# A change to a kernel

A Trainium2 kernel in raw Bass. Each change is traced through the code before it is run; then its result is given, and at the end why.

## The inputs

From the reference program:

~~~python
D_MODEL = 1024
BATCH = 1
SEQ = 1024
DEPTH = 2
DEC_BATCH = 8
DEC_SEQ = 4
PAST_LEN = 512
PAGE_SIZE = 128
F32 = jnp.float32
N_EVEN = (DEPTH + 1) // 2
N_ODD = DEPTH // 2
HEAD_DIM = 64
ROT_DIM = HEAD_DIM // 4
ROPE_THETA = 500000.0
SCALE = HEAD_DIM ** -0.5
Q_BLOCK = 128
A_HEADS = D_MODEL // (2 * HEAD_DIM)
A_KV_HEADS = 2
A_GROUP = A_HEADS // A_KV_HEADS
A_Q = A_HEADS * HEAD_DIM
A_KV = 2 * A_KV_HEADS * HEAD_DIM
A_GATE = 3 * A_HEADS
CMP_BLOCK = 32
CMP_STRIDE = 16
CMP_RATIO = CMP_BLOCK // CMP_STRIDE
SEL_BLOCK = 64
SEL_TOPN = 16
WINDOW = 512
B_DK = 128
B_DV = 128
B_HEADS = D_MODEL // (2 * B_DV)
B_W = B_HEADS * B_DK
B_V = B_HEADS * B_DV
B_CHUNK = 64
C_WINDOWS = (2, 4, 8, 16)
C_GROUPS = len(C_WINDOWS)
C_WIDTH = D_MODEL // 2
C_GDIM = C_WIDTH // C_GROUPS
POOL_BUF = max(C_WINDOWS) - 1
D_HEADS = D_MODEL // (2 * HEAD_DIM)
D_KV_HEADS = 2
D_GROUP = D_HEADS // D_KV_HEADS
D_Q = D_HEADS * HEAD_DIM
D_KV = 2 * D_KV_HEADS * HEAD_DIM
IDX_HEADS = 4
NEG = -1e30
~~~

The reference program's inputs, by name, type and shape:

~~~text
x_prompt: float32 [1, 1024, 1024]
x_sample: float32 [8, 4, 1024]
cache_a_cmp: float32 [1, 40, 128, 2, 2, 64]
cache_a_slc: float32 [1, 40, 128, 2, 2, 64]
state_a_win: float32 [1, 8, 512, 2, 2, 64]
state_b: float32 [1, 8, 4, 128, 128]
cache_d_kv: float32 [1, 40, 128, 2, 2, 64]
cache_d_idx: float32 [1, 40, 128, 64]
state_c: float32 [1, 8, 15, 512]
page_table: int32 [8, 4]
w_in_even: float32 [1, 1024, 3352]
w_out_even: float32 [1, 1024, 1024]
cmp_pe: float32 [1, 2, 32, 64]
cmp_w1: float32 [1, 2, 2048, 64]
cmp_w2: float32 [1, 2, 64, 64]
b_lb: float32 [1, 512]
b_gain: float32 [1, 128]
w_in_odd: float32 [1, 1024, 1604]
w_out_odd: float32 [1, 1024, 1024]
pool_w: float32 [1, 4, 128, 128]
pool_b: float32 [1, 512]
pool_scale: float32 [1, 512]
ffn_w1: float32 [2, 1024, 2816]
ffn_w3: float32 [2, 1024, 2816]
ffn_w2: float32 [2, 2816, 1024]
ln1_g: float32 [2, 1024]
ln1_b: float32 [2, 1024]
ln2_g: float32 [2, 1024]
ln2_b: float32 [2, 1024]
~~~

## The kernel

This version passes the check below. Parts that the changes do not touch are left out, as marked.

~~~python
from contextlib import ExitStack
import numpy as np
import concourse.bass as bass
from concourse import mybir
F32 = mybir.dt.float32
I32 = mybir.dt.int32
U32 = mybir.dt.uint32
F32R = mybir.dt.float32r
ALU = mybir.AluOpType
ACT = mybir.ActivationFunctionType
AX = mybir.AxisListType
P = 128
D_MODEL = 1024
SEQ = 1024
DEC_BATCH, DEC_SEQ, PAST = 8, 4, 512
NEW = DEC_BATCH * DEC_SEQ
T = SEQ + NEW
NCH = 3
CH = T // NCH
KT = D_MODEL // P
NT = SEQ // P
HD = 64
ROT = HD // 4
HEADS, KV_HEADS = 8, 2
GROUP = HEADS // KV_HEADS
SCALE = HD ** -0.5
# ... lines 27 to 29 left out
WINDOW = 512
CMP_BLOCK, CMP_STRIDE = 32, 16
NCP = SEQ // CMP_STRIDE - 1
NCS = (PAST + DEC_SEQ) // CMP_STRIDE - 1
B_HEADS = 4
C_WINDOWS = (2, 4, 8, 16)
POOL_BUF = 15
IDX_HEADS, IDX_DIM = 4, 64
TOPK_P, TOPK_S = 256, (PAST + DEC_SEQ) // 4
# ... lines 39 to 43 left out
KEYS_S = PAST + NEW
ROWS_S = DEC_BATCH * HEADS * DEC_SEQ
RT = ROWS_S // P
# ... lines 47 to 50 left out
N_ROPE_E, N_ROPE_O = 6, 8
# ... lines 52 to 55 left out
        self.eng, self.sem, self.n = eng, sem, 0
# ... lines 57 to 60 left out
class Stage:
    used = []
    def __init__(self, nc, name):
        self.nc, self.name, self.ctx = nc, name, ExitStack()
    def __enter__(self):
        self.ctx.__enter__()
        return self
    def __exit__(self, *a):
        return self.ctx.__exit__(*a)
    def sb(self, name, shape, dt=F32):
        return self.ctx.enter_context(self.nc.sbuf_tensor(f"{self.name}_{name}", shape, dt))
    def ps(self, name, shape, dt=F32):
        return self.ctx.enter_context(self.nc.psum_tensor(f"{self.name}_{name}", shape, dt))
    def sem(self, name):
        self.used.append(self.nc.alloc_semaphore(f"{self.name}_{name}"))
        return self.used[-1]
    def slots(self, name, n=2):
        return [self.sem(f"{name}{u}") for u in range(n)]
def free_semaphores(nc):
    nc.clear_and_free_semaphores(Stage.used)
    Stage.used.clear()
    nc.all_engine_barrier()
class Inputs:
    def __init__(self, nc, k):
        self.k = k
        self.x_loaded = [nc.alloc_semaphore(f"x_loaded{n}") for n in range(KT // 2)]
        self.consts, self.copied = nc.alloc_semaphore("consts"), nc.alloc_semaphore("rows_copied")
    def fetch_x(self, eng):
        for n, loaded in enumerate(self.x_loaded):
            eng.dma_start(self.k.xT[:, 2 * n:2 * n + 2], self.k.d["xT"][:, 2 * n:2 * n + 2]).then_inc(loaded, 16)
    def wait_x(self, eng, n):
        eng.wait_ge(self.x_loaded[n // 2], 16)
    def fetch_rest(self, eng):
        k = self.k
        for dst, src in ((k.ident, "c_ident"), (k.mean_w, "c_mean"), (k.lnp, "ln")):
            eng.dma_start(dst[:], k.d[src]).then_inc(self.consts, 16)
        eng.dma_start(k.d["win_s_old"], k.d["win"][:, DEC_SEQ:WINDOW]).then_inc(self.copied, 16)
        eng.dma_start(k.d["c_s_old"], k.d["c_old"]).then_inc(self.copied, 16)
        eng.wait_ge(self.consts, 48)
        eng.wait_ge(self.copied, 32)
class Split:
    def __init__(self, st, name, shape):
        self.high, self.low = st.sb(name + "_high", shape, F32R), st.sb(name + "_low", shape, F32R)
def split_on(dve, high_sem, count, split_sem, src, high, low):
# ... lines 105 to 116 stand in the diff
        raw = st.sb("raw", [P, 2, KT, P])
        W = Split(st, "w", [P, 2, KT, P])
        X = Split(st, "x", [P, KT, T])
        Y = st.sb("y", [P, 2, T]) if out is not None else None
        acc = st.ps("acc", [P, 2, NCH, 512])
        product, evacuated, w_high, w_split, x_high, x_split = map(
            st.sem, ("product", "evacuated", "w_high", "w_split", "x_high", "x_split"))
        w_loaded, stored = st.slots("w_loaded"), st.slots("stored")
        banks = 2 * NCH
        pairs = tiles // 2
        def load(sp, m, u):
            sp.dma_start(raw[:, u], w[m]).then_inc(w_loaded[u], 16)
        def store(sp, m, u):
            sp.wait_ge(evacuated, banks + (m + 1) * NCH)
            sp.dma_start(out[m], Y[:, u]).then_inc(stored[u], 16)
        def products(pe, m, u):
            pe.wait_ge(w_split, m + 1)
            for c in range(NCH):
                cols = slice(c * CH, (c + 1) * CH)
# ... lines 136 to 141 stand in the diff
            if used:
                dve.wait_ge(product, (m - 1) * NCH)
            split_on(dve, w_high, m + 1, w_split, raw[:, u], W.high[:, u], W.low[:, u])
        def evacuate(act, i, u):
            m = 2 * i + u
            act.wait_ge(stored[u], (i + 1) * 16)
            for c in range(NCH):
                act.wait_ge(product, m * NCH + c + 1)
                act.activation(Y[:, u, c * CH:(c + 1) * CH], acc[:, u, c, 0:CH], ACT.Copy).then_inc(evacuated, 1)
        def add(dve, m, u):
            for c in range(NCH):
                dve.wait_ge(product, m * NCH + c + 1)
                x = k.xT[:, bass.ds(m, 1), c * CH:(c + 1) * CH]
                dve.scalar_tensor_tensor(out=x, in0=x, scalar=ALPHA, in1=acc[:, u, c:c + 1, 0:CH],
                                         op0=ALU.mult, op1=ALU.add).then_inc(evacuated, 1)
        with nc.Block() as block:
            @block.sync
            def _(sp):
                load(sp, 0, 0)
                load(sp, 1, 1)
                with sp.Fori(1, pairs) as i:
                    for u in range(2):
                        sp.wait_ge(w_split, 2 * i + u - 1)
# ... lines 165 to 167 left out
                if tiles % 2:
                    sp.wait_ge(w_split, tiles - 2)
                    load(sp, tiles - 1, 0)
                if out is not None:
                    for m in range(2 * pairs - 2, tiles):
                        store(sp, m, m % 2)
                    for u in range(2):
                        sp.wait_ge(stored[u], 16 + (tiles + 1 - u) // 2 * 16)
            @block.gpsimd
            def _(pool):
                if fetch is not None:
# ... lines 179 to 186 stand in the diff
                    products(pe, tiles - 1, 0)
            @block.scalar
            def _(act):
                act.sem_inc(evacuated, banks)
                for u in range(2):
                    act.sem_inc(stored[u], 16)
                if inputs is not None:
                    inputs.fetch_x(act)
                for n in range(KT):
                    if inputs is not None:
                        inputs.wait_x(act, n)
                    act.activation(X.high[:, n], src[:, n], ACT.Copy).then_inc(x_high, 1)
# ... lines 199 to 205 left out
            def _(dve):
                split(dve, 0, 0, used=False)
                for n in range(KT):
# ... lines 209 to 211 left out
                    dve.tensor_tensor(out=X.low[:, n], in0=src[:, n], in1=X.high[:, n].bitcast(F32),
                                      op=ALU.subtract).then_inc(x_split, 1)
# ... lines 214 to 225 left out
def rope(nc, k, name, proj, tiles, rot_out):
    RING = 4
    with Stage(nc, name) as st:
        X = st.sb("x", [P, RING, T])
# ... lines 230 to 233 left out
        consts, scaled, swapped, turned, done = map(st.sem, ("consts", "scaled", "swapped", "turned", "done"))
# ... lines 235 to 277 left out
def normalize(nc, k, name, row, out=None):
    with Stage(nc, name) as st:
# ... lines 280 to 283 left out
        mean_of, centred, squared, var_of, steps, root, scaled, done, stored = map(
# ... lines 285 to 288 left out
        with nc.Block() as block:
# ... lines 290 to 314 left out
            def _(act):
# ... lines 316 to 319 left out
                def affine(c):
                    act.wait_ge(scaled, c + 1)
                    for kt in range(KT):
                        xk = k.xT[:, kt, c * CH:(c + 1) * CH]
                        act.activation(xk, xk, ACT.Identity, bias=k.lnp[:, row, 1, kt:kt + 1],
                                       scale=k.lnp[:, row, 0, kt:kt + 1]).then_inc(done, 1)
# ... lines 326 to 338 left out
def feed_forward(nc, k, name, w13, w2):
    PAIRS = FT // 2
    with Stage(nc, name) as st:
        raw13 = st.sb("raw13", [P, 2, KT, P])
        raw2 = st.sb("raw2", [P, 2, KT, P])
        W13 = Split(st, "w13", [P, 2, 2, KT, P])
        W2 = Split(st, "w2", [P, 2, KT, P])
        X = Split(st, "x", [P, KT, T])
        H = Split(st, "h", [P, 2, 2, T])
        S, G = st.sb("silu", [P, 2, CH]), st.sb("gated", [P, 2, CH])
        up, down = st.ps("up", [P, 2, NCH, 512]), st.ps("down", [P, 2, 512])
# ... lines 350 to 353 left out
        cols = lambda c: slice(c * CH, (c + 1) * CH)
# ... lines 355 to 362 left out
        with nc.Block() as block:
            @block.sync
            def _(sp):
                def load13(f, first=False):
                    if not first:
                        sp.wait_ge(w13_split, f)
                    sp.dma_start(raw13[:], w13[f]).then_inc(w13_loaded, 16)
                def step(sp, i, slot):
                    if not (isinstance(i, int) and i == PAIRS - 1):
                        for v in range(2):
                            load13(2 * i + 2 + v)
                    if not (isinstance(i, int) and i == 0):
                        sp.wait_ge(w2_split, i)
                    sp.dma_start(raw2[:], w2[i]).then_inc(w2_loaded, 16)
                load13(0, first=True)
                load13(1)
                pipeline(sp, step)
            @block.tensor
            def _(pe):
                def make(f, u):
                    pe.wait_ge(w13_split, f + 1)
                    for c in range(NCH):
                        pe.wait_ge(h_split, f * NCH + c + 1)
# ... lines 386 to 391 stand in the diff
                    for n in range(outs):
                        m, c = divmod(n, NCH)
                        pe.wait_ge(added, i * outs + n + 1)
# ... lines 395 to 405 stand in the diff
            def _(act):
                act.sem_inc(h_split, NCH)
                act.sem_inc(added, 2)
                for n in range(KT):
                    act.activation(X.high[:, n], k.xT[:, n], ACT.Copy).then_inc(x_high, 1)
                def step(act, i, slot):
                    for n in range(2 * NCH):
                        s, c = 2 * NCH * i + n, n % NCH
                        act.wait_ge(gate, s + 1)
                        act.activation(S[:, n % 2], up[:, 0, c, 0:CH], ACT.Silu).then_inc(activated, 1)
                        act.wait_ge(gated, s + 1)
                        if n == 0 and not (isinstance(i, int) and i < 2):
                            act.wait_ge(product, (i - 1) * outs)
                        act.activation(H.high[:, slot, n // NCH, cols(c)], G[:, n % 2], ACT.Copy).then_inc(h_high, 1)
                pipeline(act, step)
            @block.vector
            def _(dve):
                def split13(i, u, used=True):
                    f = 2 * i + u
                    dve.wait_ge(w13_loaded, (f + 1) * 16)
                    if used:
                        dve.wait_ge(value, (f - 1) * NCH)
                    split_on(dve, w13_high, f + 1, w13_split, raw13[:], W13.high[:, u], W13.low[:, u])
                def hidden(i, slot, v):
                    for c in range(NCH):
# ... lines 431 to 433 left out
                        dve.wait_ge(value, s + 1)
                        dve.tensor_tensor(out=G[:, n % 2], in0=S[:, n % 2], in1=up[:, 1, c, 0:CH], op=ALU.mult).then_inc(gated, 1)
# ... lines 436 to 452 left out
                def step(dve, i, slot):
                    last = isinstance(i, int) and i == PAIRS - 1
                    hidden(i, slot, 0)
                    if not last:
                        split13(i + 1, 0)
                    hidden(i, slot, 1)
                    if not (isinstance(i, int) and i == 0):
                        add(i - 1, first=isinstance(i, int) and i == 1)
                    if not last:
                        split13(i + 1, 1)
                    split2(i)
# ... lines 464 to 471 left out
def spread(ap, axis, n):
    wide = ap.unsqueeze(axis)
    shape = list(wide.shape)
    shape[axis] = n
    return wide.broadcast_to(shape)
class Gather:
    def __init__(self, st, name, width):
        self.rows = st.sb(name, [P, DEC_BATCH * N_PAGES, width])
        self.table = st.sb(name + "_table", [1, DEC_BATCH * N_PAGES], I32)
        self.st, self.name, self.gathers = st, name, 0
    def fetch(self, eng, k, cache):
        self.gathers += 1
        self.arrived, table_sem = (self.st.sem(f"{self.name}_{n}{self.gathers}") for n in ("arrived", "table"))
        eng.dma_start(self.table[:], k.d["table"]).then_inc(table_sem, 16)
        eng.wait_ge(table_sem, 16)
        with eng.Fori(0, DEC_BATCH * N_PAGES) as n:
            page = eng.value_load(self.table[0:1, bass.ds(n, 1)], min_val=0, max_val=POOL_PAGES - 1)
            eng.dma_start(self.rows[:, n, 0:k.d[cache].shape[-1]], k.d[cache][bass.ds(page, 1)].rearrange("a p c -> p (a c)")).then_inc(self.arrived, 16)
    def wait(self, eng):
        eng.wait_ge(self.arrived, 16 * DEC_BATCH * N_PAGES)
def compress(nc, k, nsa, gather):
    with Stage(nc, "compress") as st:
        END = SEQ + DEC_BATCH * PAST
        BLOCKS = END // CMP_STRIDE
        rows = st.sb("rows", [P, 2, END + CMP_BLOCK])
        W1 = st.sb("w1", [P, 2, CMP_BLOCK, P])
        W2 = st.sb("w2", [P, 2, P])
        bias = st.sb("bias", [P, 2])
# ... lines 500 to 509 left out
        with nc.Block() as block:
# ... lines 511 to 515 left out
            def _(sp):
                nsa.fetch(sp)
                sp.wait_ge(zeroed, 2)
                for h in range(KV_HEADS):
                    at = slice(h * HD, (h + 1) * HD)
# ... lines 521 to 544 left out
            def _(pe):
# ... lines 546 to 567 left out
                for b in range(DEC_BATCH):
                    at = at_request(b)
# ... lines 570 to 572 left out
def attend_prompt(nc, k, name, o_at, branches, gates, fetch, beside=None):
    with Stage(nc, name) as st:
        nb = len(branches)
        span = lambda j, br: (branches[br].lo(j), branches[br].hi(j))
        def heads_of(j, br):
            lo, hi = span(j, br)
# ... lines 579 to 581 left out
        U = len(units)
        ends = [u for u in range(U) if u == U - 1 or units[u + 1][:2] != units[u][:2]]
        group = lambda u: sum(e < u for e in ends)
        S_in = st.sb("scores", [P, 2, SEQ])
# ... lines 586 to 592 left out
        scores = st.ps("scores_acc", [P, 2, SEQ])
# ... lines 594 to 748 left out
class Branch:
    def __init__(self, q, keys, lo, hi, mask, value):
        self.q, self.keys, self.lo, self.hi, self.mask, self.value = q, keys, lo, hi, mask, value
# ... lines 752 to 770 left out
    def __init__(self, own, rows, keys, value, new_key=None, new_value=None):
        self.own, self.rows, self.keys, self.value, self.new_key, self.new_value = own, rows, keys, value, new_key, new_value
def attend_sample(nc, k, name, o_at, q_new, keys, mask, gates, first):
    with Stage(nc, name) as st:
        own, rows = keys.own, keys.rows
        new = keys.new_key is not None
        n_keys = own * rows + (NEW if new else 0)
        tiles = [(n, rows) for n in range(own)] + ([(own, NEW)] if new else [])
# ... lines 779 to 781 left out
        S = st.sb("s", [P, RT, KEYS_S])
# ... lines 783 to 864 left out
        rot = st.sb("rot", [P, N_ROPE_E, T])
        rot_sem = st.sem("rot")
        nsa_.fetch = lambda sp: sp.dma_start(rot[:], k.d["rot_e"].rearrange("m p t -> p m t")).then_inc(rot_sem, 16)
# ... lines 868 to 874 left out
            causal = sp_.sb("causal", [P, SEQ])
            window = sp_.sb("window", [P, WINDOW + P])
# ... lines 877 to 881 left out
            vtok = sp_.sb("vtok", [P, 2, NT, P])
# ... lines 883 to 885 left out
                loaded, sig = ld.sem("loaded"), ld.sem("sig")
# ... lines 887 to 906 left out
                acc = gs.ps("acc", [P, RT, 24])
# ... lines 908 to 977 left out
            loaded, f_loaded, steps, sig, logged = (ld.sem(n) for n in ("loaded", "f_loaded", "steps", "sig", "logged"))
# ... lines 979 to 1026 left out
        acc = st.ps("acc", [P, 2, NT, P])
        acc_s = st.ps("acc_s", [DEC_SEQ, 2, 512])
        loaded, dist, decay, q_made, k_made, product, masked, added, diffed, cleared = map(
            st.sem, ("loaded", "dist", "decay", "q_made", "k_made", "product", "masked", "added", "diffed", "cleared"))
# ... lines 1031 to 1035 left out
        cols = lambda l: slice(0, T if l in srow else SEQ)
# ... lines 1037 to 1039 left out
        at = {n: i for i, n in enumerate(levelled)}
# ... lines 1041 to 1146 left out
def gla_chunks(nc, k, CHUNKS, Q, K, B, V, att, att_s):
    NC = len(CHUNKS)
    with Stage(nc, "chk") as st:
# ... lines 1150 to 1177 left out
        G = st.sb("g", [P, B_HEADS, T])
        gain = st.sb("gain", [P, 1])
        S = st.sb("s", [P, 2, B_HEADS, P])
# ... lines 1181 to 1186 left out
        (loaded, zeroed, gated, turned, copied, updated, state, out_made, squared, rooted, chain_sem, normed_sem, oturned, placed) = map(st.sem, ("loaded", "zeroed", "gated", "turned", "copied", "updated", "state", "out_made",
                                          "squared", "rooted", "chain", "normed", "oturned", "placed"))
        s_loaded, stored = st.slots("s_loaded"), st.slots("stored")
        before = lambda n: S[:, n % 2] if n < NT else S_in[:, n % 2]
        after = lambda n: S[:, (n + 1) % 2] if n < NT else S_out[:, n % 2]
# ... lines 1192 to 1309 left out
                place(NC - 1)
def pooling(nc, k):
    G = len(C_WINDOWS)
    EXT = POOL_BUF + DEC_SEQ
    with Stage(nc, "pooling") as st:
        U = st.sb("u", [P, G, SEQ])
        X = st.sb("ext", [P, G, DEC_BATCH, EXT])
# ... lines 1317 to 1342 stand in the diff
                        dve.tensor_copy(dst[:, 0:w], src[:, 0:w])
                        dve.tensor_tensor(out=dst[:, w:SEQ], in0=src[:, w:SEQ], in1=src[:, 0:SEQ - w], op=ALU.add)
# ... lines 1345 to 1352 stand in the diff
                for g in range(G):
                    dve.wait_ge(product, g + 1)
                    dve.tensor_scalar(k.oT[:, g].rearrange("p (c t) -> p c t", c=NCH), acc[:, g % 2, :, 0:CH],
                                      bias[:, g:g + 1], scale[:, g:g + 1], ALU.add, ALU.mult).then_inc(out_sem, 1)
            @block.tensor
            def _(pe):
                n = 0
                for g, window in enumerate(C_WINDOWS):
                    n += window.bit_length() - 1 + 3
                    pe.wait_ge(steps, n)
                    if g >= 2:
                        pe.wait_ge(out_sem, g - 1)
                    for c in range(NCH):
                        mm = pe.matmul(acc[:, g % 2, c, 0:CH], W[:, g], pooled[:, g, c * CH:(c + 1) * CH], start=True, stop=True)
                    mm.then_inc(product, 1)
def dsa(nc, k, gather):
    with Stage(nc, "dsa") as st:
        rot = st.sb("rot", [P, 5, T])
        causal = st.sb("causal", [P, SEQ])
        vtok = st.sb("vtok", [P, NT, P])
        vnew = st.sb("vnew", [NEW, P])
        iw = st.sb("iw", [P, NT + 1, IDX_HEADS])
        want, width = (st.sb(n, [P, NT - TOPK_P // P + 1]) for n in ("want", "width"))
        loaded = st.sem("loaded")
        first = TOPK_P // P
# ... lines 1378 to 1383 stand in the diff
            scaled = ld.sem("scaled")
            with nc.Block() as block:
                @block.sync
                def _(sp):
                    for dst, src in ((rot[:], k.d["rot_o"][0:5].rearrange("m p t -> p m t")), (want[:], k.d["c_want"]),
                                     (index[:], k.d["rot_o"][5:8].rearrange("m p t -> p m t")), (width[:], k.d["c_width"]), (causal[:], k.d["c_causal"]),
                                     (vT[:], k.d["po"][O_V]), (wT[:], k.d["po"][O_IW, 0:IDX_HEADS])):
                        sp.dma_start(dst, src).then_inc(loaded, 16)
                    sp.wait_ge(loaded, 112)
                @block.vector
                def _(dve):
                    dve.wait_ge(loaded, 112)
# ... lines 1396 to 1425 stand in the diff
            keysT = ss.sb("keysT", [P, DEC_BATCH, PAST])
            with Stage(nc, "dsam") as ms:
                acc = ms.ps("acc", [P, RT, 1024])
                loads, rowed, kept = (ms.sem(n) for n in ("loads", "rowed", "kept"))
                with nc.Block() as block:
                    @block.sync
                    def _(sp):
                        sp.dma_start(rows_of[:], k.d["c_rows"]).then_inc(loads, 16)
                        gather.wait(sp)
                    @block.tensor
                    def _(pe):
                        pe.wait_ge(loads, 16)
                        for rt in range(RT):
                            pe.matmul(acc[:, rt, 0:512], rows_of[:, rt], best_s[:, 0:512], start=True, stop=True)
                            pe.matmul(acc[:, rt, 512:KEYS_S], rows_of[:, rt], best_s[:, 512:KEYS_S], start=True,
                                      stop=True).then_inc(rowed, 1)
                    @block.vector
                    def _(dve):
                        dve.wait_ge(rowed, RT)
                        dve.tensor_copy(smask[:], acc[:, :, 0:KEYS_S]).then_inc(kept, 1)
            turn_tiles(nc, "dsak", k, [(pages[:, n, 0:P], keysT[:, n // N_PAGES, (n % N_PAGES) * P:(n % N_PAGES + 1) * P])
                                       for n in range(DEC_BATCH * N_PAGES)])
            attend_sample(nc, k, "dsaq", 4, rot[:, 0:GROUP, SEQ:T],
# ... lines 1449 to 1455 stand in the diff
            pages = ds.sb("pages", [P, DEC_BATCH * N_PAGES, 2, IDX_DIM])
            doubled = ds.sem("doubled")
            with nc.Block() as block:
                @block.vector
                def _(dve):
                    gather.wait(dve)
                    dve.tensor_copy(pages[:], spread(gather.rows[:, :, 0:IDX_DIM], 2, 2)).then_inc(doubled, 1)
# ... lines 1463 to 1468 left out
        acc = st.ps("acc", [P, 2, SEQ])
        sk = st.ps("by_key", [P, 2, 512])
        loaded, scored, rectified, summed, keyed, kept_sem, chain_sem = (
            st.sem(n) for n in ("loaded", "scored", "rectified", "summed", "keyed", "kept", "chain"))
        units = [(j, hh) for j in range(first, NT) for hh in range(IDX_HEADS)] + [(NT, hh) for hh in range(IDX_HEADS)]
        width = lambda j: (j + 1) * P if j < NT else KEYS_S
        rows = lambda j: P if j < NT else NEW
        dst = lambda j: best[:, at[j]:at[j] + width(j)] if j < NT else best_s[:]
        with nc.Block() as block:
            @block.sync
            def _(sp):
                sp.dma_start(smask[:], k.d["c_imask"]).then_inc(loaded, 16)
            @block.tensor
            def _(pe):
                for g in range(2):
                    half = slice(g * IDX_DIM, (g + 1) * IDX_DIM)
# ... lines 1485 to 1494 left out
                for n, (j, hh) in enumerate(units):
                    half = slice((hh % 2) * IDX_DIM, (hh % 2 + 1) * IDX_DIM)
# ... lines 1497 to 1511 left out
            def _(act):
                act.wait_ge(keyed, 1)
                for r, lo, hi in ((P, 0, N_PAGES), (NEW, N_PAGES, N_PAGES + 1)):
                    for g in range(2):
                        dst = kept[0:r, lo:hi].rearrange("p n (i g c) -> p n i g c", i=2, g=2)[:, :, :, g]
                        src = sk[0:r, g, lo * 2 * NEW:hi * 2 * NEW].rearrange("p (n i c) -> p n i c", i=2, c=NEW)
                        ins = act.activation(dst, src, ACT.Copy)
                ins.then_inc(kept_sem, 1)
                for n, (j, hh) in enumerate(units):
                    act.wait_ge(scored, n + 1)
                    if n >= 2:
                        act.wait_ge(summed, n - 1)
                    act.activation(R[0:rows(j), n % 2, 0:width(j)], acc[0:rows(j), n % 2, 0:width(j)], ACT.Relu).then_inc(rectified, 1)
            @block.vector
            def _(dve):
                link = Chain(dve, chain_sem)
# ... lines 1528 to 1533 stand in the diff
                        ins = dve.tensor_scalar(dst(j), src, w, None, ALU.mult)
                    else:
                        ins = dve.scalar_tensor_tensor(out=dst(j), in0=src, scalar=w, in1=dst(j), op0=ALU.mult, op1=ALU.add)
                    ins.then_inc(summed, 1)
                    dve.wait_ge(summed, n + 1)
                    if hh == IDX_HEADS - 1:
                        m = causal[:, SEQ - (j + 1) * P:SEQ] if j < NT else smask[:]
                        link(dve.tensor_tensor(out=dst(j), in0=dst(j), in1=m, op=ALU.add))
# ... lines 1542 to 1549 stand in the diff
        self.want, self.width = want[:, self.lo:self.lo + n], width[:, self.lo:self.lo + n]
        self.tiles, at = [], 0
        for m, (score, rows, _) in enumerate(tiles):
            w = score.shape[-1]
            self.tiles.append((m, rows, w, score, flip[0:rows, at:at + w], hits[0:rows, at:at + w]))
            at += w
        small = lambda what, dt=F32: st.sb(f"{name}_{what}", [P, n], dt)
        self.count, self.sign, self.rank, self.ge, self.cut, self.left = map(small, ("count", "sign", "rank", "ge", "cut", "left"))
        self.thr, self.cand, self.keep = (small(what, U32) for what in ("thr", "cand", "keep"))
        self.bit = self.BITS
    def start(self, dve, link):
        count, sign, rank, ge, want, width = self.count, self.sign, self.rank, self.ge, self.want, self.width
        link(dve.memset(count[:], 0.0))
        dve.memset(self.thr[:], 0)
        dve.memset(self.cand[:], 0)
        link(dve.memset(self.one[:], 1.0))
        for m, r, w, score, flip, hits in self.tiles:
            ins = dve.tensor_scalar(hits, score, 0.0, None, ALU.is_ge, ALU.add, accum_out=count[0:r, m:m + 1])
        link(ins)
        link(dve.tensor_tensor(out=ge[:], in0=count[:], in1=want, op=ALU.is_ge))
        link(dve.tensor_scalar(sign[:], ge[:], 2.0, -1.0, ALU.mult, ALU.add))
        link(dve.tensor_tensor(out=rank[:], in0=want, in1=width, op=ALU.subtract))
        link(dve.scalar_tensor_tensor(out=rank[:], in0=want, scalar=1.0, in1=rank[:], op0=ALU.mult, op1=ALU.add))
        link(dve.tensor_scalar(rank[:], rank[:], -1.0, None, ALU.add))
        link(dve.tensor_tensor(out=rank[:], in0=rank[:], in1=ge[:], op=ALU.mult))
        link(dve.tensor_tensor(out=rank[:], in0=rank[:], in1=want, op=ALU.subtract))
        link(dve.tensor_tensor(out=rank[:], in0=rank[:], in1=width, op=ALU.add))
        link(dve.tensor_scalar(rank[:], rank[:], 1.0, None, ALU.add))
        for m, r, w, score, flip, hits in self.tiles:
            ins = dve.tensor_scalar(flip, score, sign[0:r, m:m + 1], None, ALU.mult)
        link(ins)
    def step(self, dve, link):
        thr, cand, count, keep = self.thr, self.cand, self.count, self.keep
        self.bit -= 1
        link(dve.tensor_scalar(cand[:], thr[:], 1 << self.bit, None, ALU.bitwise_or))
        for m, r, w, score, flip, hits in self.tiles:
            ins = dve.tensor_scalar(hits, flip, cand[0:r, m:m + 1].bitcast(F32), None, ALU.is_ge, ALU.add,
                                    accum_out=count[0:r, m:m + 1])
        link(ins)
        link(dve.tensor_tensor(out=keep[:], in0=count[:], in1=self.rank[:], op=ALU.is_ge))
        link(dve.copy_predicated(thr[:], keep[:], cand[:]))
    def finish(self, dve, link):
        cut, left, count, cum = self.cut, self.left, self.count, self.cum
        link(dve.tensor_tensor(out=cut[:], in0=self.thr[:].bitcast(F32), in1=self.sign[:], op=ALU.mult))
        for m, r, w, score, flip, hits in self.tiles:
            ins = dve.tensor_scalar(hits, score, cut[0:r, m:m + 1], None, ALU.is_gt, ALU.add, accum_out=count[0:r, m:m + 1])
        link(ins)
        link(dve.tensor_tensor(out=left[:], in0=self.want, in1=count[:], op=ALU.subtract))
        for m, r, w, score, flip, hits in self.tiles:
            c = cut[0:r, m:m + 1]
            link(dve.tensor_scalar(hits, score, c, None, ALU.is_equal))
            link(dve.tensor_tensor_scan(cum[0:r, 0:w], self.one[0:r].to_broadcast([r, w]), hits, 0.0, ALU.mult, ALU.add))
            link(dve.scalar_tensor_tensor(out=flip, in0=cum[0:r, 0:w], scalar=left[0:r, m:m + 1],
                                          in1=hits, op0=ALU.is_le, op1=ALU.mult))
            link(dve.scalar_tensor_tensor(out=hits, in0=score, scalar=c, in1=flip, op0=ALU.is_gt, op1=ALU.add))
            link(dve.tensor_scalar(score, hits, -NEG, NEG, ALU.mult, ALU.add))
# ... lines 1606 to 1608 left out
        sb = lambda n, s: ctx.enter_context(nc.sbuf_tensor(n + "_sb", s, F32))
# ... lines 1610 to 1614 left out
def trunk(nc, d):
    with ExitStack() as ctx:
# ... lines 1617 to 1619 left out
        with Stage(nc, "even") as st:
            k.oT = st.sb("oT", [P, KT, T])
            with Stage(nc, "pages") as pg:
                gather = Gather(pg, "kv", 2 * P)
                def fetch(pool):
                    gather.fetch(pool, k, "cache_cmp")
                    inputs.fetch_rest(pool)
# ... lines 1627 to 1636 left out
        with Stage(nc, "odd") as st:
            k.oT = st.sb("oT", [P, KT, T])
            gather = Gather(st, "odd_kv", 2 * P)
# ... lines 1640 to 1648 left out
def shape_constants():
# ... lines 1650 to 1654 left out
    half = ROT // 2
    inv = f(500000.0) ** (-np.arange(half, dtype=f) / f(half))
    ang = (pos[None, :] * inv[:, None].astype(f)).astype(f)
    cos, sin, rot = np.ones((P, T), f), np.zeros((P, T), f), np.zeros((P, P), f)
# ... lines 1659 to 1685 left out
    win = np.concatenate([np.where(np.arange(PAST)[None] >= t[:, None], 0, NEG), new], 1)
    c["c_smask"] = np.stack([slc, win]).reshape(2, RT, P, KEYS_S).transpose(2, 0, 1, 3)
    c["c_imask"] = np.concatenate([np.zeros((NEW, PAST)), np.where((tb[None] == tb[:, None]) & (tt[None] <= tt[:, None]), 0, NEG)], 1)
    c["c_scan"] = np.broadcast_to(np.where(np.arange(T) < SEQ, np.arange(T) % P != 0, np.arange(T) % DEC_SEQ != 0), (P, T))
    def level(n, w):
        s, u = np.arange(n)[:, None], np.arange(n)[None, :]
        if w == 0:
            return s == u
# ... lines 1694 to 1700 stand in the diff
    want[:NEW, -1], width[:NEW, -1] = TOPK_S, KEYS_S
    c["c_want"], c["c_width"] = want, width
    return {n: np.ascontiguousarray(a, dtype=f) for n, a in c.items()}
def pair_heads(w):
    n = w.shape[0]
    return w.reshape(n, KV_HEADS, GROUP, HD).transpose(0, 2, 1, 3).reshape(n, HEADS * HD)
def column_tiles(w):
    i, o = w.shape
# ... lines 1709 to 1711 left out
def layouts(a):
# ... lines 1713 to 1715 left out
    q, kvc, kvs, kvw, gate, bq, bf, bi, bg = np.split(w, np.cumsum([512, 256, 256, 256, 24, 512, 512, 512]), axis=1)
    gate = gate.reshape(D_MODEL, KV_HEADS, GROUP, 3).transpose(0, 3, 2, 1).reshape(D_MODEL, 24)
    out["w_in_e"] = column_tiles(np.concatenate(
        [pair_heads(q), kvs[:, :P], kvw[:, :P], kvs[:, P:], kvw[:, P:], kvc, bq, bf, bi, bg, padded(gate, P)], 1))
    u, q, kv, iq, ik, iw = np.split(a["w_in_odd"][0], np.cumsum([512, 512, 256, 256, 64]), axis=1)
# ... lines 1721 to 1735 left out
    for name, src in (("cache_cmp", "cache_a_cmp"), ("cache_slc", "cache_a_slc"), ("cache_dkv", "cache_d_kv"), ("cache_idx", "cache_d_idx")):
# ... lines 1737 to 1768 left out
    return tuple(np.ascontiguousarray(x) for x in out)
# ... lines 1770 to 1775 left out
    for n, shape in OUTPUTS.items():
# ... lines 1777 to 1780 left out
~~~

## The check

Each version is built for the chip and then run in the instruction-level simulator with its race detector on. The run must end, and the outputs must be finite and agree with the reference within bounds. A version can fail by a data race, a semaphore race, a deadlock, NaN or inf, wrong values, a read of memory that it has not written, or a refusal by the build. The simulator fills memory that was never written with NaN and refuses most reads of bytes that still belong to an earlier tile. The race detector takes semaphore waits and drains, with what follows from them, as order. Queue order serves between TensorE's matmuls and transposes, except in the row-tile case below; on another engine it does not order a compute instruction's write after an earlier compute instruction's read, whatever the distance. It also counts as data races, when nothing orders them, two engines on one PSUM bank and 32-partition quadrant, reads included; two matmuls from different row tiles of one tiling mode into one bank and quadrant; and two Pool instructions in which different Q7 cores both read or both write the same 16 partitions, the cores being counted from each operand's start partition. A wait on an engine's compute instruction covers its earlier compute instructions. Most reads of SBUF or PSUM bytes last written under another tensor's name are refused, padding included.

## Change 1, to the kernel above

~~~diff
--- before.py
+++ after.py
@@ -105,12 +105,14 @@
     dve.tensor_copy(high, src).then_inc(high_sem, 1)
     dve.wait_ge(high_sem, count)
     dve.tensor_tensor(out=low, in0=src, in1=high.bitcast(F32), op=ALU.subtract).then_inc(split_sem, 1)
+def multiply_tile(pe, out, w, x, n, depth):
+    (wh, wl), (xh, xl) = w(n), x(n)
+    pe.matmul(out, wh, xh, start=n == 0, stop=False)
+    pe.matmul(out, wh, xl, start=False, stop=False)
+    return pe.matmul(out, wl, xh, start=False, stop=n == depth - 1)
 def multiply(pe, out, w, x, depth):
     for n in range(depth):
-        (wh, wl), (xh, xl) = w(n), x(n)
-        pe.matmul(out, wh, xh, start=n == 0, stop=False)
-        pe.matmul(out, wh, xl, start=False, stop=False)
-        mm = pe.matmul(out, wl, xh, start=False, stop=n == depth - 1)
+        mm = multiply_tile(pe, out, w, x, n, depth)
     return mm
 def dense(nc, k, name, w, tiles, src, out=None, fetch=None, inputs=None):
     with Stage(nc, name) as st:
@@ -136,6 +138,17 @@
                 pe.wait_ge(evacuated, m * NCH + c + 1)
                 multiply(pe, acc[:, u, c, 0:CH], lambda n: (W.high[:, u, n], W.low[:, u, n]),
                          lambda n: (X.high[:, n, cols], X.low[:, n, cols]), KT).then_inc(product, 1)
+        def first_products(pe):
+            pe.wait_ge(w_split, 1)
+            pe.wait_ge(evacuated, NCH)
+            for n in range(KT):
+                pe.wait_ge(x_split, n + 1)
+                for c in range(NCH):
+                    cols = slice(c * CH, (c + 1) * CH)
+                    mm = multiply_tile(pe, acc[:, 0, c, 0:CH], lambda n: (W.high[:, 0, n], W.low[:, 0, n]),
+                                       lambda n: (X.high[:, n, cols], X.low[:, n, cols]), n, KT)
+                    if n == KT - 1:
+                        mm.then_inc(product, 1)
         def split(dve, i, u, used=True):
             m = 2 * i + u
             dve.wait_ge(w_loaded[u], (i + 1) * 16)
@@ -179,8 +192,9 @@
                     fetch(pool)
             @block.tensor
             def _(pe):
-                pe.wait_ge(x_split, KT)
-                with pe.Fori(0, pairs) as i:
+                first_products(pe)
+                products(pe, 1, 1)
+                with pe.Fori(1, pairs) as i:
                     for u in range(2):
                         products(pe, 2 * i + u, u)
                 if tiles % 2:
@@ -386,6 +400,17 @@
                         for half, done in ((0, gate), (1, value)):
                             multiply(pe, up[:, half, c, 0:CH], lambda n: (W13.high[:, u, half, n], W13.low[:, u, half, n]),
                                      lambda n: (X.high[:, n, cols(c)], X.low[:, n, cols(c)]), KT).then_inc(done, 1)
+                def make_first():
+                    pe.wait_ge(w13_split, 1)
+                    pe.wait_ge(h_split, NCH)
+                    for n in range(KT):
+                        pe.wait_ge(x_split, n + 1)
+                        for c in range(NCH):
+                            for half, done in ((0, gate), (1, value)):
+                                mm = multiply_tile(pe, up[:, half, c, 0:CH], lambda n: (W13.high[:, 0, half, n], W13.low[:, 0, half, n]),
+                                                   lambda n: (X.high[:, n, cols(c)], X.low[:, n, cols(c)]), n, KT)
+                                if n == KT - 1:
+                                    mm.then_inc(done, 1)
                 def use(i, slot):
                     pe.wait_ge(w2_split, i + 1)
                     pe.wait_ge(h_split, (i + 1) * 2 * NCH + NCH)
@@ -395,11 +420,13 @@
                         multiply(pe, down[:, n % 2, 0:CH], lambda f: (W2.high[:, f, m], W2.low[:, f, m]),
                                  lambda f: (H.high[:, slot, f, cols(c)], H.low[:, slot, f, cols(c)]), 2).then_inc(product, 1)
                 def step(pe, i, slot):
-                    make(2 * i, 0)
+                    if isinstance(i, int) and i == 0:
+                        make_first()
+                    else:
+                        make(2 * i, 0)
                     make(2 * i + 1, 1)
                     if not (isinstance(i, int) and i == 0):
                         use(i - 1, 1 - slot)
-                pe.wait_ge(x_split, KT)
                 pipeline(pe, step)
                 use(PAIRS - 1, (PAIRS - 1) % 2)
             @block.scalar
@@ -1317,26 +1344,29 @@
         A, B = st.sb("a", [P, SEQ]), st.sb("b", [P, SEQ])
         As, Bs = st.sb("as", [P, DEC_BATCH, EXT]), st.sb("bs", [P, DEC_BATCH, EXT])
         pooled = st.sb("pooled", [P, G, T])
-        count = st.sb("count", [P, G, SEQ])
+        count = st.sb("count", [P, G, max(C_WINDOWS)])
         W = st.sb("w", [P, G, P])
         bias, scale = st.sb("bias", [P, G]), st.sb("scale", [P, G])
         acc = st.ps("acc", [P, 2, NCH, 512])
         loaded, steps, product, out_sem = (st.sem(n) for n in ("loaded", "steps", "product", "out"))
+        g_loaded = st.slots("g_loaded", G)
         with nc.Block() as block:
             @block.sync
             def _(sp):
                 u = k.d["po"][O_U:O_U + G]
-                for dst, src in ((U[:], u[:, :, 0:SEQ].rearrange("m p t -> p m t")), (X[:, :, :, 0:POOL_BUF], k.d["state_c"]),
-                                 (count[:], k.d["c_count"]), (W[:], k.d["pool_w"]), (bias[:], k.d["pool_b"]),
-                                 (scale[:], k.d["pool_scale"])):
+                sp.dma_start(count[:], k.d["c_count"]).then_inc(loaded, 16)
+                for g in range(G):
+                    sp.dma_start(U[:, g], u[g, :, 0:SEQ]).then_inc(g_loaded[g], 16)
+                    sp.dma_start(X[:, g, :, 0:POOL_BUF], k.d["state_c"][:, g]).then_inc(g_loaded[g], 16)
+                    sp.dma_start(X[:, g, :, POOL_BUF:EXT], u[g, :, SEQ:T].rearrange("p (b t) -> p b t", t=DEC_SEQ)).then_inc(g_loaded[g], 16)
+                for dst, src in ((W[:], k.d["pool_w"]), (bias[:], k.d["pool_b"]), (scale[:], k.d["pool_scale"])):
                     sp.dma_start(dst, src).then_inc(loaded, 16)
-                for g in range(G):
-                    sp.dma_start(X[:, g, :, POOL_BUF:EXT], u[g, :, SEQ:T].rearrange("p (b t) -> p b t", t=DEC_SEQ)).then_inc(loaded, 16)
             @block.vector
             def _(dve):
                 link = Chain(dve, steps)
-                dve.wait_ge(loaded, 16 * (6 + G))
+                dve.wait_ge(loaded, 64)
                 for g, window in enumerate(C_WINDOWS):
+                    dve.wait_ge(g_loaded[g], 48)
                     src, src_s, d, w = U[:, g], X[:, g], 0, 1
                     while w < window:
                         dst, dst_s = (A, As) if d == 0 else (B, Bs)
@@ -1345,8 +1375,11 @@
                         dve.tensor_copy(dst_s[:, :, 0:w], src_s[:, :, 0:w])
                         link(dve.tensor_tensor(out=dst_s[:, :, w:EXT], in0=src_s[:, :, w:EXT], in1=src_s[:, :, 0:EXT - w], op=ALU.add))
                         src, src_s, d, w = dst, dst_s, 1 - d, 2 * w
-                    link(dve.tensor_tensor(out=pooled[:, g, 0:SEQ], in0=src[:, 0:SEQ], in1=count[:, g], op=ALU.mult))
-                    link(dve.tensor_tensor(out=pooled[:, g, 0:SEQ], in0=pooled[:, g, 0:SEQ], in1=U[:, g], op=ALU.subtract))
+                    link(dve.scalar_tensor_tensor(out=pooled[:, g, 0:SEQ], in0=src[:, 0:SEQ], scalar=1.0 / window,
+                                                  in1=U[:, g], op0=ALU.mult, op1=ALU.subtract))
+                    head = slice(0, max(C_WINDOWS))
+                    link(dve.tensor_tensor(out=pooled[:, g, head], in0=src[:, head], in1=count[:, g], op=ALU.mult))
+                    link(dve.tensor_tensor(out=pooled[:, g, head], in0=pooled[:, g, head], in1=U[:, g, head], op=ALU.subtract))
                     link(dve.scalar_tensor_tensor(out=pooled[:, g, SEQ:T].rearrange("p (b t) -> p b t", t=DEC_SEQ),
                                                   in0=src_s[:, :, POOL_BUF:EXT], scalar=1.0 / window,
                                                   in1=X[:, g, :, POOL_BUF:EXT], op0=ALU.mult, op1=ALU.subtract))
@@ -1378,6 +1411,12 @@
         at = {j: sum((i + 1) * P for i in range(first, j)) for j in range(first, NT + 1)}
         best = st.sb("best", [P, at[NT]])
         best_s = st.sb("best_s", [NEW, KEYS_S])
+        half = first + (NT - first + 1) // 2 + 1
+        tile = lambda j: (best[:, at[j]:at[j + 1]], P, j - first)
+        groups = [[tile(j) for j in range(first, half)], [tile(j) for j in range(half, NT)] + [(best_s[:], NEW, NT - first)]]
+        room = Selection.room(st, gather.rows[:].rearrange("p n c -> p (n c)"),
+                              max(sum(scores.shape[-1] for scores, _, _ in tiles) for tiles in groups))
+        selections = [Selection(st, f"g{n}", tiles, want, width, room) for n, tiles in enumerate(groups)]
         with Stage(nc, "dsal") as ld:
             index = ld.sb("index", [P, 3, T])
             vT, wT = ld.sb("vT", [P, T]), ld.sb("wT", [IDX_HEADS, T])
@@ -1396,30 +1435,31 @@
                     dve.tensor_scalar(wT[:], wT[:], (IDX_HEADS * IDX_DIM) ** -0.5, None, ALU.mult).then_inc(scaled, 1)
             turn_tiles(nc, "dsat", k, [(vT[:, j * P:(j + 1) * P], vtok[:, j]) for j in range(NT)] + [(vT[:, SEQ:T], vnew[:])]
                        + [(wT[:, j * P:min((j + 1) * P, T)], iw[0:min(P, T - j * P), j]) for j in range(NT + 1)])
-            index_scores(nc, k, gather, index, iw, causal, best, best_s, first, at)
+            index_scores(nc, k, gather, index, iw, causal, best, best_s, first, at, half, selections[0])
         pages = gather.rows
-        half = first + (NT - first + 1) // 2 + 1
-        tile = lambda j: (best[:, at[j]:at[j + 1]], P, j - first)
-        groups = [[tile(j) for j in range(first, half)], [tile(j) for j in range(half, NT)] + [(best_s[:], NEW, NT - first)]]
-        with Stage(nc, "sel") as sl:
-            room = Selection.room(sl, max(sum(scores.shape[-1] for scores, _, _ in tiles) for tiles in groups), SEQ)
-            selections = [Selection(sl, f"g{n}", tiles, want, width, room) for n, tiles in enumerate(groups)]
-            def beside(dve, link, j, n, of):
-                if j >= half:
-                    return
-                chosen, lo, hi = (selections[0], 0, first) if j < first else (selections[1], first, half)
-                work = lambda x: (x * (x + 1) - lo * (lo + 1)) / (hi * (hi + 1) - lo * (lo + 1))
-                before = lambda m: round(Selection.BITS * (work(j) + (work(j + 1) - work(j)) * m / of))
-                if j == lo and n == 0:
-                    chosen.start(dve, link)
-                for _ in range(before(n), before(n + 1)):
-                    chosen.step(dve, link)
-                if j == hi - 1 and n == of - 1:
-                    chosen.finish(dve, link)
-            attend_prompt(nc, k, "dsaa", 4, [
-                Branch(rot, rot[:, 4], lambda j: 0, lambda j: (j + 1) * P,
-                       lambda j: causal[:, SEQ - (j + 1) * P:SEQ] if j < first else best[:, at[j]:at[j + 1]],
-                       lambda kt: vtok[:, kt])], None, lambda sp: gather.fetch(sp, k, "cache_dkv"), beside)
+        bits = [chosen.bit for chosen in selections]
+        chosen_sem = st.sem("chosen")
+        def beside(dve, link, j, n, of):
+            if j >= half:
+                return
+            m, lo, hi = (0, 0, first) if j < first else (1, first, half)
+            chosen = selections[m]
+            work = lambda x: (x * (x + 1) - lo * (lo + 1)) / (hi * (hi + 1) - lo * (lo + 1))
+            before = lambda v: round(bits[m] * (work(j) + (work(j + 1) - work(j)) * v / of))
+            if j == lo and n == 0 and m == 1:
+                chosen.start(dve, link)
+            for _ in range(before(n), before(n + 1)):
+                chosen.step(dve, link)
+            if j == hi - 1 and n == of - 1:
+                chosen.finish(dve, link)
+                dve.sem_inc(chosen_sem, 1)
+        def fetch(sp):
+            sp.wait_ge(chosen_sem, len(selections))
+            gather.fetch(sp, k, "cache_dkv")
+        attend_prompt(nc, k, "dsaa", 4, [
+            Branch(rot, rot[:, 4], lambda j: 0, lambda j: (j + 1) * P,
+                   lambda j: causal[:, SEQ - (j + 1) * P:SEQ] if j < first else best[:, at[j]:at[j + 1]],
+                   lambda kt: vtok[:, kt])], None, fetch, beside)
         with Stage(nc, "dsas") as ss:
             smask = ss.sb("smask", [P, RT, KEYS_S])
             rows_of = ss.sb("rows_of", [NEW, RT, P])
@@ -1449,7 +1489,7 @@
                           SampleKeys(N_PAGES, P, lambda b: keysT[:, b],
                                      lambda b, n: pages[:, b * N_PAGES + n, P:2 * P], rot[:, 4, SEQ:T], vnew[:]),
                           lambda rt: smask[:, rt], None, True)
-def index_scores(nc, k, gather, index, iw, causal, best, best_s, first, at):
+def index_scores(nc, k, gather, index, iw, causal, best, best_s, first, at, half, chosen):
     with Stage(nc, "idx") as st:
         pastT = st.sb("pastT", [P, DEC_BATCH, PAST])
         with Stage(nc, "idxd") as ds:
@@ -1528,6 +1568,10 @@
                 dve.wait_ge(loaded, 16)
                 for n, (j, hh) in enumerate(units):
                     r = rows(j)
+                    if j == half and hh == 0:
+                        chosen.start(dve, link)
+                    if j >= half:
+                        chosen.step(dve, link)
                     dve.wait_ge(rectified, n + 1)
                     src, w = R[0:r, n % 2, 0:width(j)], iw[0:r, j, hh:hh + 1]
                     if hh == 0:
@@ -1542,8 +1586,8 @@
 class Selection:
     BITS = 31
     @staticmethod
-    def room(st, width, widest):
-        return [st.sb(n, [P, w]) for n, w in (("flip", width), ("hits", width), ("cum", widest), ("one", 1))]
+    def room(st, free, width):
+        return free[:, 0:width], free[:, width:2 * width], free[:, 2 * width:2 * width + SEQ], st.sb("one", [P, 1])
     def __init__(self, st, name, tiles, want, width, room):
         flip, hits, self.cum, self.one = room
         self.lo, n = tiles[0][2], len(tiles)
@@ -1694,7 +1738,8 @@
         return (s // (2 * w) == u // (2 * w)) & (s % (2 * w) < w) & (u % (2 * w) >= w)
     c["c_levels"] = np.stack([level(P, w) for w in (0,) + LEVELS], 1)
     c["c_levels_s"] = np.stack([level(DEC_SEQ, w) for w in (0,) + LEVELS_S], 1)
-    c["c_count"] = np.broadcast_to(np.stack([1.0 / np.minimum(np.arange(SEQ) + 1, w) for w in C_WINDOWS]), (P, 4, SEQ))
+    c["c_count"] = np.broadcast_to(np.stack([1.0 / np.minimum(np.arange(max(C_WINDOWS)) + 1, w) for w in C_WINDOWS]),
+                                   (P, len(C_WINDOWS), max(C_WINDOWS)))
     first = TOPK_P // P
     want, width = np.ones((P, NT - first + 1)), np.ones((P, NT - first + 1))
     want[:, :-1], width[:, :-1] = TOPK_P, np.arange(first + 1, NT + 1) * P
~~~

### Trace

1. Inventory, in diff order.
- `multiply_tile` is factored out of `multiply`; same three matmuls.
- `dense`: `first_products` (acc slot 0, three banks; `w_split`, `evacuated`, `x_split`, `product`), and a peeled first pair.
- `feed_forward`: `make_first` (six `up` banks; `gate`, `value`), and the `x_split` wait moves.
- `pooling`: `count` shrinks to [P,4,16], per-group `g_loaded` semaphores, new arithmetic into `pooled`, all chained on `steps`.
- `dsa`: the selections are built early, their room lies in `gather.rows`; new `bits`, `chosen_sem`, `fetch`.
- `index_scores`: runs `chosen.start` and steps between score units.
- `Selection.room` returns slices; `c_count` shrinks to 16 columns.

2. `dense`. `first_products` waits `w_split` 1 and `evacuated` NCH = 3; ACT starts with `act.sem_inc(evacuated, banks)` = 6, so this passes. Does interleaving three accumulation groups clear partial sums? Each `acc[:, 0, c]` is 512 fp32 = 2 KiB, one whole bank, and the Trainium skill's PSUM page confines the clearing of `has_written` to the output's own bank. The groups for c = 0, 1, 2 are in three banks, with start only at n = 0 and stop at n = 7. No clearing crosses.
`product` rises by one per c at n = 7, giving 1, 2, 3 as before. Then `products(pe, 1, 1)` waits `w_split` 2 and `evacuated` 4..6, met by the initial 6. The loop resumes at pair 1 with m = 2, 3, the old numbering. `x_split` n + 1 comes from DVE after the subtraction that reads `X.high[:, n]`; the wait in front of it is in a left-out line.

3. `feed_forward`. `make_first` waits `h_split` 3, supplied by `act.sem_inc(h_split, NCH)`. `up` is 6 banks, one per (half, c), so its six open groups are separate. At n = 7, `gate` and `value` each get three increments in c order, which ACT and DVE consume by s + 1. The last `x_split` wait is KT, so `make(1, 1)` also has all of X. ACT reads bank (0,0) after `gate` 1, while the PE goes on in other banks. This closes.

4. `pooling`, loads. `loaded` collects count, W, bias, scale: 4 × 16 = 64, equal to `dve.wait_ge(loaded, 64)`. Each `g_loaded[g]` collects U, the old state and the new tokens: 48, equal to its wait. Waiting for the full total is the sound form for several DMAs on one semaphore. U[:, g] is [P,1024] against `u[g, :, 0:SEQ]`, and `state_c[:, g]` is [P,8,15]. Shapes agree.

5. `pooling`, values. Beyond column 15 the divisor is the window for every window up to 16, so `1.0 / window` is right there. The head 0:16 is rewritten as src × count − U, with `count[:, g]` 16 wide. Values are right once everything is finished.

6. `pooling`, who waits for `pooled`? The PE block is in the printed code and in no hunk: `n += window.bit_length() - 1 + 3` then `pe.wait_ge(steps, n)`. How many links does DVE make per group now? Each doubling has one link (the three lines before it, `tensor_copy` and `tensor_tensor` on `dst` and `tensor_copy` on `dst_s`, have none), so log2(window) = `bit_length() - 1`. Before the change three links followed: mult, subtract, sample tail. That matches the + 3, so a link counts one. After the change four follow: the full-width `scalar_tensor_tensor`, head mult, head subtract, sample tail.
DVE totals after each group: g = 0: 1 + 4 = 5; g = 1: 5 + 2 + 4 = 11; g = 2: 11 + 3 + 4 = 18; g = 3: 18 + 4 + 4 = 26.
PE waits: 4, 9, 15, 22.

7. What is missing at each wait?
- g = 0, steps ≥ 4: doubling, full-width, head mult and head subtract are done. The fifth instruction, writing `pooled[:, 0, SEQ:T]`, is not covered. The matmul for c = 2 reads columns 704:1056, which include 1024:1056.
- g = 1, steps ≥ 9: doublings are 6 and 7, full-width 8, head mult 9. The head subtract (10) writes columns 0:16 that c = 0 reads, and the tail (11) is open.
- g = 2, steps ≥ 15: doublings 12..14, full-width 15; head mult, subtract and tail are open.
- g = 3, steps ≥ 22: doublings 19..22; nothing of `pooled[:, 3]` is covered.
Could another wait cover them? For g ≥ 2 there is `pe.wait_ge(out_sem, g - 1)`. The out loop comes after all groups on DVE, so `out_sem` ≥ 1 follows every `steps` link, the 26th included. That orders groups 2 and 3 after all DVE writes. Step 7's list for g = 2 and g = 3 is thereby corrected: they are safe.
For g = 0 and 1 there is no such wait: `if g >= 2` excludes them. DVE's own waits after each link order DVE only. So the reads of `pooled[:, 0]` and `pooled[:, 1]` are unordered with DVE writes, on every schedule.

8. Does this show as a race or as an unwritten read? For g = 0, c = 2 runs behind two 352-column matmuls, so the 32-column tail write may well have landed. For g = 1, c = 0 reads bytes already written by the full-width instruction, concurrently with the head subtract. The detector needs only the missing order, whatever the timing.

9. `dsa`. first = 2, half = 6. Widths: (3+4+5+6)·128 = 2304; 7·128 + 8·128 + 544 = 2464. The room takes 2·2464 + 1024 = 5952 of 32·256 = 8192 columns. Group 0's tiles j = 2..5 are scored before `j == half`. Units with j ≥ 6 are 12, so 12 steps run and 19 bits remain, which `bits` records. `gather.rows` is read into `pages` in the earlier block before flip and hits overwrite it. `fetch` waits `chosen_sem` 2, raised after each `finish`, whose last link is waited. Where `attend_prompt` calls `fetch` is left out.

10. Weighing. The PSUM groups and load counts close. The stale `+ 3` is certain: the PE is released one link early at g = 0 and two early at g = 1, against DVE writes to `pooled`. An unwritten tail read at g = 0 is possible only by timing, while the missing order is there always. The forecast is a data race in SBUF between the DVE writes of `pooled` and the pooling matmuls.

Verdict before the run: it fails with a data race (chance of passing: 3 in 100).

### Result

The version failed with a data race.

~~~text
RaceCondition: Single-core race (core 0)
READ(pooling_pooled) without proper synchronization with prior op WRITE(pooling_pooled) which is DVE instruction #1784, but this READ is only synchronized with DVE instructions through #1783.
Prior Instruction I-12653 : DVE TensorScalarPtr wait:S[pooling_steps]>=4 out=[dt.float32@pooling_pooled_set+1024:[[4224, 128], [1, 32]]] in=[dt.float32@pooling_as_set+15:[[152, 128], [19, 8], [1, 4]], 0.5, dt.float32@pooling_ext_set+15:[[608, 128], [19, 8], [1, 4]]] op0=AluOpType.mult reverse0=False op1=AluOpType.subtract reverse1=False apply_transpose=False is_tensor_scalar_addr=False is_scalar_tensor_tensor=True is_tensor_tensor_scan=False negate_second_output=False  update:S[pooling_steps]++1
Current Instruction I-12740 :  PE Matmult out=[dt.float32@pooling_acc_set+1024:[[3072, 128], [1, 352]]] in=[dt.float32@pooling_pooled_set+704:[[4224, 128], [1, 352]], dt.float32@pooling_w_set:[[512, 128], [1, 128]]] start_tensor_calc=True stop_tensor_calc=True tile_size=(128, 128) tile_position=(0, 0)  update:S[pooling_product]++1
~~~

## Trying a fix

Steps 6 and 7 found this: DVE #1784 (I-12653), which waits `pooling_steps` >= 4 and raises it to 5, is the tail write at `pooled` +1024. PE I-12740, reading 352 columns from +704, is ordered only through #1783. The stale `+ 3` must count four closing links.

~~~diff
--- before.py
+++ after.py
@@ -1392,5 +1392,5 @@
                 n = 0
                 for g, window in enumerate(C_WINDOWS):
-                    n += window.bit_length() - 1 + 3
+                    n += window.bit_length() - 1 + 4
                     pe.wait_ge(steps, n)
                     if g >= 2:
~~~

The PE waits become 5, 11, 18 and 26, exactly the DVE totals after each group, so the head and tail writes of `pooled` are all ordered before its matmuls. The largest wait equals the final total, and no DVE step before it waits for the PE, so no deadlock follows. The remaining risk is a second fault in `dsa`: the left-out place where `attend_prompt` calls `fetch`, which now waits for `chosen_sem`, or the room in `gather.rows`. Chance of passing: 88 in 100.

The patched version passed the check.

The run confirms the count of four closing links and shows no fault in `dsa`, the risk that the forecast tied partly to a left-out line; the patched version was not run on a chip. The patch cures the fault: the waits for groups 0 and 1 cover just their missing writes, and those for groups 2 and 3 add no order beyond `out_sem`. It gives up no part of the change, and no other printed place needs mending.

## Why change 1 failed

The rule is that a wait for at least a count covers only the writes that the counted increments follow. It rests on the Trainium skill's architecture page: engines run in parallel and synchronize only through semaphores. Before the change three links closed each group, so `+ 3` reached its last write.

A chip can be harmed: PE may use a stale tail in group 0 or a half-finished head in group 1. How often is not run.

The trace in hindsight. The forecast was right. Steps 6 and 7 decided it, and they hold: four links against `+ 3`, and the reads of groups 0 and 1 left open. Step 7 corrects its own list for groups 2 and 3, where `out_sem` covers the writes. The group 1 race is by arithmetic; the message does not name it. The patched version leaves the PSUM groups, the room in `gather.rows` and the `chosen_sem` order untouched, and its pass agrees with steps 2, 3 and 9. Step 2 left a DVE wait, and step 9 the call of `fetch`, to left-out lines.

To carry over. When a change adds or removes instructions that increment a counted semaphore, recompute every wait that derives its threshold from the old count, and check which writes the last increments cover.
